# A change to a kernel

A Trainium2 kernel in raw Bass. Each change is traced through the code before it is run; then its result is given, and at the end why.

## The inputs

From the reference program:

~~~python
D_MODEL = 2048
BATCH = 1
SEQ = 256
DEPTH = 1
N_Q_HEADS = 16
N_KV_HEADS = 4
Q_GROUP = N_Q_HEADS // N_KV_HEADS
HEAD_DIM = 128
WINDOW = 128
BLOCK = 128
ATTN_WIDTH = N_Q_HEADS * HEAD_DIM
KV_WIDTH = N_KV_HEADS * HEAD_DIM
SSM_WIDTH = D_MODEL // 2
SSM_GROUP = 16
SSM_GROUPS = SSM_WIDTH // SSM_GROUP
SSM_STATE = 64
DT_MIN = 1e-3
DT_MAX = 1e-1
PEER_HEADS = 8
N_KEYS = 128
N_EXPERTS = N_KEYS * N_KEYS
PEER_QDIM = 256
PEER_HALF = PEER_QDIM // 2
PEER_TOPK = 16
PEER_TOKEN_BLOCK = 128
RMS_EPS = 1e-6
IN_WIDTH = ATTN_WIDTH + 2 * KV_WIDTH + SSM_WIDTH + 2 * D_MODEL
IN_SPLITS = (ATTN_WIDTH, ATTN_WIDTH + KV_WIDTH, ATTN_WIDTH + 2 * KV_WIDTH,
             ATTN_WIDTH + 2 * KV_WIDTH + SSM_WIDTH,
             ATTN_WIDTH + 2 * KV_WIDTH + SSM_WIDTH + D_MODEL)
MIX_WIDTH = D_MODEL
ATTN_WIDTH_2 = MIX_WIDTH // 2
REC_WIDTH = MIX_WIDTH - ATTN_WIDTH_2
N_ATTN_HEADS = 8
V_HEAD_DIM = ATTN_WIDTH_2 // N_ATTN_HEADS
QK_NOPE_DIM = 128
QK_ROPE_DIM = 64
Q_BLOCK = 128
def setup_inputs(seed=0):
    out = dict(first_inputs(seed))
    for name, value in second_inputs(seed + 1).items():
        if name != "x":
            out[name + "_2"] = value
    return out
def setup_inputs(seed=0):
    import zlib
    import numpy as np
    out = dict(_drawn_inputs(seed))
    spreads = {}
    factors = {'mix_norm_g': 3.569,
     'q_norm_g': 6.414,
     'k_norm_g': 6.442,
     'attn_sink': 3.943,
     'ssm_a_re': 64.0,
     'q_norm_g_2': 2.703,
     'k_head_norm_g_2': 2.68,
     'b_rgate_2': 6.192,
     'b_igate_2': 2.901,
     'ffn_norm_g_2': 7.547,
     'ssm_b_re': 2.902,
     'ssm_b_im': 2.893,
     'ssm_c_re': 2.805,
     'ssm_c_im': 2.923,
     'ffn_norm_g': 4.398,
     'conv_b_2': 3.257,
     'attn_out_norm_g_2': 2.903,
     'rec_out_norm_g_2': 2.909}
    for name, (base, spread) in spreads.items():
        noise = np.random.default_rng([zlib.crc32(name.encode()), seed]).standard_normal(out[name].shape)
        drawn = base * np.exp(spread * noise) if base else spread * noise
        out[name] = __import__('jax').numpy.asarray(drawn.astype(out[name].dtype))
    for name, factor in factors.items():
        out[name] = (out[name] * factor).astype(out[name].dtype)
    return out
~~~

## The kernel

This version passes the check below. Parts that the changes do not touch are left out, as marked.

~~~python
from contextlib import ExitStack
import numpy as np
import concourse.bass as bass
from concourse import mybir
F32 = mybir.dt.float32
I32 = mybir.dt.int32
U32 = mybir.dt.uint32
ALU = mybir.AluOpType
ACT = mybir.ActivationFunctionType
AX = mybir.AxisListType.X
ds = bass.ds
P = 128
T = 256
NT = T // P
D = 2048
KD = D // P
SLOTS = 8
SLOT = 2048
# ... lines 19 to 22 left out
HUGE = 1e30
NQ, NKV, HD, WINDOW = 16, 4, 128, 128
GQ = NQ // NKV
SSM_W = 1024
SSM_K = SSM_W // P
# ... lines 28 to 34 stand in the diff
W_C = Q_LORA + KV_LORA + ROPE
# ... lines 36 to 41 left out
R_U, R_QKV, R_GATE, R_GLU, R_AO, R_WO, R_PQ = 0, 1, 4, 8, 10, 12, 14
R_IN2, R_MID, R_WO2, R_PQ2 = 16, 19, 20, 22
# ... lines 44 to 46 left out
class Steps:
    def __init__(self, eng, sem):
        self.eng, self.sem, self.n = eng, sem, 0
    def add(self, ins):
        ins.then_inc(self.sem, 1)
        self.n += 1
        return self.n
    def wait(self, upto=None):
        upto = self.n if upto is None else upto
        if upto:
            self.eng.wait_ge(self.sem, upto)
    def link(self, ins):
        self.add(ins)
        self.wait()
    def clear(self):
# ... lines 62 to 67 stand in the diff
        def sb(name, cols, dt=F32):
            return ctx.enter_context(nc.sbuf_tensor(name, [P, cols], dt))
        def sem(name):
            return ctx.enter_context(nc.semaphore(name))
        wring = sb("wring", SLOTS * SLOT)
        big = sb("big", SLOTS * SLOT)
        xs = sb("xs", NT * D)
# ... lines 75 to 81 stand in the diff
        h = hs[:, :].rearrange("p (t c) -> p t c", t=NT)
        hT = ht[:, :].rearrange("p (k n) -> p k n", k=KD)
# ... lines 84 to 87 left out
        ident = cn[:, 0:128]
        iota_t = cn[:, 128:384]
# ... lines 90 to 93 left out
        sink = cn[:, 562:578]
        nsink = cn[:, 578:594]
        ssm_d = cn[:, 594:602]
        stat = cn[:, 602:634]
# ... lines 98 to 103 stand in the diff
        mb = psum[6:8]
        x_loaded = sem("x_loaded")
        small_loaded = sem("small_loaded")
        wfull = [sem(f"wfull{b}") for b in range(SLOTS)]
        wused = [sem(f"wused{b}") for b in range(SLOTS)]
# ... lines 109 to 113 left out
        h_ready = sem("h_ready")
# ... lines 115 to 161 left out
        sk_evac = sem("key_scores_evacuated")
# ... lines 163 to 172 stand in the diff
        par_ready = sem("par_ready")
# ... lines 174 to 207 left out
        turn_over = sem("turn_over")
        gain = sc[:, 0:D]
        def cut(base, sizes):
            at, res = base, []
            for n in sizes:
                res.append((at, at + n))
                at += n
            return res
# ... lines 216 to 243 left out
        glu_sg = big[:, 14336:15360].rearrange("p (t c) -> p t c", t=NT)
        q_bank, k_bank, pt_bank, o_bank = tb, mb[0], tb[0], tb[1]
        UA = NT * GQ
# ... lines 247 to 258 stand in the diff
        q2 = big[:, 5760:8832].rearrange("p (t h c) -> p t h c", t=NT, h=NH2)
        kv2 = big[:, 8832:12928].rearrange("p (t h c) -> p t h c", t=NT, h=NH2)
        cT = big[:, 12928:14464].rearrange("p (k n) -> p k n", k=6)
        g_cq, g_ckv = big[:, 14464:14976], big[:, 14976:15232]
# ... lines 263 to 265 left out
        rnd = big[:, 15778:15906].rearrange("p (j t c) -> p j t c", j=2, t=NT)
# ... lines 267 to 313 left out
        def _(sp):
# ... lines 315 to 324 left out
            for t in range(NT):
                sp.dma_start(x[:, t, :], a["x"][0, t * P:(t + 1) * P, :]).then_inc(x_loaded, 16)
# ... lines 327 to 331 left out
            with sp.Fori(0, 2) as i:
                for b in range(SLOTS):
                    w = w_ga if b % 4 < 2 else w_gb
                    k = (b % 2) * KS
                    fill(b, w[:, k:k + KS, ds(i * 1024 + (b // 4) * 512, 512)], i + R_GLU)
            with sp.Fori(0, 2) as i:
                fill_round(w_ao, i + R_AO, i * 1024)
            with sp.Fori(0, 2) as i:
# ... lines 340 to 345 stand in the diff
                    lo, hi = ((0, 512), (512, W_C))[g] if r == 0 else (W_C + (2 * r - 2 + g) * 512,
# ... lines 347 to 352 left out
            sp.wait_ge(wused[7], R_MID)
            sp.sem_inc(wfull[7], 16)
            for r, k0 in ((0, 8), (1, 0)):
                for b in range(SLOTS):
                    k = k0 + (b % 2) * KS
# ... lines 358 to 372 stand in the diff
                                      pattern=[[-1, P]], channel_multiplier=1))
            st.link(pool.iota(iota_t, pattern=[[1, T]], base=0, channel_multiplier=0,
                             allow_small_or_imprecise_dtypes=True))
            for half in range(2):
                rows = slice(64 * half, 64 * half + 64)
# ... lines 378 to 383 left out
            st.wait()
            pool.sem_inc(consts_ready, 1)
# ... lines 386 to 397 left out
            pool.sem_inc(dist_ready, 1)
            pool.wait_ge(dist_ready, 2)
            for sign in (1, -1):
# ... lines 401 to 422 stand in the diff
                    np.float32(ROPE_THETA) ** np.float32(-i / np.float32(ROPE // 2)))))
            st.wait()
            pool.sem_inc(inv_ready, 1)
            pool.wait_ge(qk2_msq, 1)
            st.link(pool.memset(causal, 0.0))
            for lo in (0, 2 * P):
                st.link(pool.affine_select(out=causal[:, lo:lo + P], in_=causal[:, lo:lo + P], compare_op=ALU.is_ge,
# ... lines 430 to 437 stand in the diff
                g, per = b // 4, kt // KS
                if b % per == 0 and used is not None:
# ... lines 440 to 442 left out
                for kk in range(KS):
                    k = (b % per) * KS + kk
                    for t in range(NT):
                        mm = pe.matmul(dense_bank[2 * pair + t][:, 0:w_cols], lhs[:, k, t * P:(t + 1) * P],
                                       wslot[:, b, kk * w_cols:(kk + 1) * w_cols], start=(k == 0),
                                       stop=(k == kt - 1))
                mm.then_inc(wused[b], 1)
# ... lines 450 to 608 left out
            def peer_scores(layer, r_pq, b_pq):
# ... lines 610 to 615 left out
                for n in range(4):
                    if n >= 2:
                        pe.wait_ge(keys_evac, 4 * layer + n - 1)
                    for j in range(4):
                        i = n * 4 + j
                        tr = pe.transpose(tb[n % 2][:, j * P:(j + 1) * P], key_n[:, i // 2, i % 2, :], ident)
                    tr.then_inc(keys_t, 1)
                pe.wait_ge(keys_evac, 4 * layer + 4)
                for g in range(2):
                    pe.wait_ge(pair_evac[g], 2 * b_pq + 4)
                for n in range(8):
                    if n >= 2:
                        pe.wait_ge(sk_evac, 8 * layer + n - 1)
                    for j in range(4):
                        t, i = n // 4, (n % 4) * 4 + j
# ... lines 631 to 637 stand in the diff
                for hh in range(NH2):
                    if hh >= 2:
                        pe.wait_ge(gate_act, 2 * (hh - 1))
                    for g in range(2):
                        mm = pe.matmul(mb[hh % 2][:, g * T:(g + 1) * T], w_gates[:, g, hh, :], xcT[:, hh, :],
                                       start=(g == 0), stop=True, skip_group_check=True)
                    mm.then_inc(gate_mm, 1)
            pe.wait_ge(par_loaded, 16 * 7)
            pe.transpose(mb[0][:, 0:80], par_rows, ident[0:80, 0:80]).then_inc(par_t, 1)
# ... lines 647 to 693 left out
            with pe.Fori(0, NH2 // 2) as i2:
# ... lines 695 to 711 left out
                for e in range(2):
# ... lines 713 to 716 left out
                    tr.then_inc(pt2_done, 1)
                for e in range(2):
# ... lines 719 to 721 left out
                    for n, (t, key) in enumerate(((0, 0), (1, 0), (1, 1))):
                        mm = pe.matmul(dense_bank[e][:, t * P:(t + 1) * P], head_v[e][:, key, :],
                                       prob2T[e][:, n * P:(n + 1) * P], start=(n == 0), stop=(n != 1),
                                       skip_group_check=True)
                    mm.then_inc(o2_done, 1)
            for b in (6, 7):
                dense_slot(b, R_WO2, hT[:, 8:16, :], 2 * B_WO2 + 2, kt=8)
            branch_sums(att_sq, 2)
            pe.wait_ge(mixed_ready, 2)
# ... lines 731 to 736 stand in the diff
            def norm_rms(m):
# ... lines 738 to 860 left out
            def peer_head(layer, g, keys, r_pq, gain_after):
# ... lines 862 to 867 left out
                with act.Fori(0, 2) as i:
                    for g in range(2):
                        act.wait_ge(wused[4 * g + 3], i + r_pq + 1)
# ... lines 871 to 874 left out
                for n in range(4):
                    act.wait_ge(keys_t, 4 * layer + n + 1)
                    act.activation(keyT[:, n * 4:(n + 1) * 4, :].rearrange("p j c -> p (j c)"), tb[n % 2][:, :],
                                   ACT.Copy).then_inc(keys_evac, 1)
                for n in range(8):
                    act.wait_ge(sk_done, 8 * layer + n + 1)
                    act.activation(kscore[:, n * 512:(n + 1) * 512], mb[n % 2][:, :], ACT.Copy).then_inc(sk_evac, 1)
            def peer_soft(u, b):
# ... lines 883 to 904 stand in the diff
            act.dma_start(gain, a["mix_norm_g_2"][0].partition_broadcast(P)).then_inc(gain_loaded, 16)
            rows = 0
            for name in ("conv_w_2", "conv_b_2", "b_rgate_2", "b_igate_2", "lru_lambda_2", "attn_out_norm_g_2",
                         "rec_out_norm_g_2"):
                src = (a[name][0].rearrange("j (k p) -> (j k) p", p=P) if name == "conv_w_2"
                       else a[name][0].rearrange("(k p) -> k p", p=P))
                n = src.shape[0]
                act.dma_start(par_rows[rows:rows + n, :], src).then_inc(par_loaded, 16)
# ... lines 913 to 1023 left out
        def _(v):
            st = Steps(v, dve)
            v.sem_inc(bu_used, 2)
            v.sem_inc(de_ready, 2)
            v.sem_inc(y_evac, 1)
# ... lines 1029 to 1036 stand in the diff
                                                   stat[:, t:t + 1]))
                    v.tensor_scalar(stat[:, 2 + t:3 + t], stat[:, t:t + 1], 1.0 / D, EPS, ALU.mult,
                                    ALU.add).then_inc(msq_ready, 1)
                v.wait_ge(gain_loaded, 16 * (m + 1))
                for t in range(NT):
                    v.wait_ge(rms_ready, 2 * m + t + 1)
                    st.link(v.reciprocal(stat[:, 6 + t:7 + t], stat[:, 4 + t:5 + t]))
                    v.scalar_tensor_tensor(h[:, t, :], x[:, t, :], stat[:, 6 + t:7 + t], gain, ALU.mult,
                                           ALU.mult).then_inc(h_ready, 1)
# ... lines 1046 to 1094 left out
            def ssm_tile(k):
# ... lines 1096 to 1117 left out
                for s in range(8):
# ... lines 1119 to 1144 left out
                    st.wait(z3)
# ... lines 1146 to 1150 left out
                kk = ds(k, 1)
                v.scalar_tensor_tensor(yT[:, kk, :].rearrange("p a n -> p (a n)"),
                                       uT[:, kk, :].rearrange("p a n -> p (a n)"), ssm_d[:, kk],
                                       tb[1][:, 0:T], ALU.mult, ALU.add).then_inc(y_evac, 1)
                v.wait_ge(y_evac, k + 2)
                v.sem_inc(turn_over, 1)
# ... lines 1157 to 1162 stand in the diff
            v.scalar_tensor_tensor(dist, dist, -1.0, dist, ALU.mult, ALU.max).then_inc(dist_ready, 1)
# ... lines 1164 to 1167 left out
            st.wait()
# ... lines 1169 to 1228 left out
            with v.Fori(0, 2) as i:
                for g in range(2):
# ... lines 1231 to 1239 left out
                    st.wait()
                v.sem_inc(turn_over, 1)
                st.clear()
            v.sem_inc(merged_ready, 2)
            def add_to_x(r):
                with v.Fori(0, 2) as i:
                    for g in range(2):
                        v.wait_ge(wused[4 * g + 3], i + r + 1)
                        for t in range(NT):
                            xc = x[:, t, ds(i * 1024 + g * 512, 512)]
                            v.tensor_tensor(xc, dense_bank[2 * g + t][:, :], xc, ALU.add).then_inc(pair_evac[g], 1)
            add_to_x(R_WO)
# ... lines 1252 to 1272 stand in the diff
                pos = usub(rPU)
                st.link(v.max(top[:, 0:8], cand))
                st.add(v.max_index(pos[:, 0:8], top[:, 0:8], cand))
                st.link(v.match_replace(sub(rCB), top[:, 0:8], cand, -HUGE))
# ... lines 1277 to 1346 stand in the diff
            norm(2)
# ... lines 1348 to 1353 left out
            st.wait()
# ... lines 1355 to 1535 left out
            v.sem_inc(x_ready, 8)
            norm(3)
            peer_units(1)
def kernel(**inputs):
# ... lines 1540 to 1549 stand in the diff
    got = run_bass_kernel_spmd(nc, [arrays], core_ids=[0]).results
    return np.asarray(got[0]["out0"])
~~~

## The check

Each version is built for the chip and then run in the instruction-level simulator with its race detector on. The run must end, and the outputs must be finite and agree with the reference within bounds. A version can fail by a data race, a semaphore race, a deadlock, NaN or inf, wrong values, a read of memory that it has not written, or a refusal by the build. The simulator fills memory that was never written with NaN and refuses most reads of bytes that still belong to an earlier tile.

## Change 1, to the kernel above

~~~diff
--- before.py
+++ after.py
@@ -28,7 +28,13 @@
 PAIRS = 4
 NKEY, TOPK, PH = 128, 16, 8
 UNITS = NT * PH
-GROUNDS = 2 * TOPK // SLOTS
+TOK_G = P // TOPK
+GRP = P // TOK_G
+RING = 8
+GATHERS = 2 * UNITS * TOPK
+DENSE = 32
+DENSE_E = DENSE * NKEY
+SKIP = 32768
 Q_LORA, KV_LORA, ROPE, NH2 = 512, 256, 64, 8
 NOPE = 128
 QKD = NOPE + ROPE
@@ -62,6 +68,19 @@
         self.wait()
         self.eng.sem_clear(self.sem)
         self.n = 0
+def down_place(u, k):
+    return TOPK + (u - 1) * 2 * TOPK + 2 * k + 1 if u else k
+def up_place(u, g):
+    return TOPK + u * 2 * TOPK + 2 * g if u < UNITS - 1 else GATHERS - TOPK + g
+def quarter_at(n):
+    return min(4 + n * 8 // 7, 4 * DENSE)
+FIRST_UP = 150
+def gate_batch_at(n):
+    if 113 <= n < 129:
+        return n - 113
+    return n - 133 + 16 if 133 <= n < 149 else None
+def up_part_at(n):
+    return min(max(n - FIRST_UP, 0) * 8 // 7, 4 * DENSE)
 def two_blocks(nc, a, out):
     ctx = ExitStack()
     with ctx:
@@ -75,7 +94,7 @@
         hs = sb("hs", NT * D)
         ht = sb("ht", KD * T)
         sc = sb("sc", 7168)
-        cn = sb("cn", 860)
+        cn = sb("cn", 912)
         wslot = wring[:, :].rearrange("p (s c) -> p s c", s=SLOTS)
         gslot = big[:, :].rearrange("p (s c) -> p s c", s=SLOTS)
         x = xs[:, :].rearrange("p (t c) -> p t c", t=NT)
@@ -98,6 +117,10 @@
         iota16 = cn[:, 128:144]
         ones_c = cn[:, 636:637]
         par = cn[:, 640:752]
+        tok_mod = cn[:, 752:760]
+        tok_div = cn[:, 760:776]
+        col_mask = cn[:, 776:904].rearrange("p (r c) -> p r c", r=4)
+        row_a = cn[:, 904:912]
         psum = [ctx.enter_context(nc.psum_tensor(f"bank{i}", [P, 512], F32)) for i in range(8)]
         dense_bank = psum[0:4]
         tb = psum[4:6]
@@ -163,10 +186,30 @@
         topk_v = sem("topk_values")
         topk_e = sem("topk_exp")
         stage_ready = sem("indices_ready")
-        gfull = [sem(f"gfull{b}") for b in range(SLOTS)]
-        gused = [sem(f"gused{b}") for b in range(SLOTS)]
-        gathers_issued = sem("gathers_issued")
+        spread_ready = sem("indices_spread")
+        turned = sem("indices_turned")
+        stage_t_ready = sem("indices_by_row_ready")
+        row_full = [sem(f"row_full{b}") for b in range(RING)]
+        dots_done = sem("expert_dots")
+        up_used = sem("up_rows_used")
         gelu_ready = sem("gelu_ready")
+        wrep_ready = sem("weights_spread")
+        v_done = sem("weights_turned")
+        stat_ready = sem("weight_blocks_ready")
+        acc_used = sem("row_sums_used")
+        sdn_full = [sem(f"dense_down_full{b}") for b in range(2)]
+        sdn_used = sem("dense_down_used")
+        sup_full = [sem(f"dense_up_full{b}") for b in range(2)]
+        sup_used = sem("dense_up_used")
+        dd_evac = sem("dense_down_evacuated")
+        du_evac = sem("dense_up_evacuated")
+        sel_done = sem("selections_transposed")
+        sel_ready = sem("selections_ready")
+        hot_ready = sem("one_hots_ready")
+        gate_done = sem("dense_gates_done")
+        gate_evac = sem("dense_gates_evacuated")
+        x_rows = sem("x_with_gathered_experts")
+        x_dense = sem("x_with_dense_experts")
         out_done = sem("out_done")
         par_loaded = sem("par_loaded")
         par_t = sem("par_transposed")
@@ -247,12 +290,24 @@
         pqT = big[:, 0:4096].rearrange("p (k n) -> p k n", k=KD)
         key_n = big[:, 4096:6144].rearrange("p (h s c) -> p h s c", h=PH, s=2)
         keyT = big[:, 6144:8192].rearrange("p (j c) -> p j c", j=KD)
-        kscore = ht[:, :]
-        (rW1, rW2, rCA, rCB, rO1, rO2, rV, rIF, rTP, rPF, rIS, rAC, rGE, rWT, rGT, rSS) = cut(
-            0, [256, 256, 256, 256, 256, 256, 32, 32, 32, 32, 32, 32, 32, 32, 32, 8])
+        kscore = wring[:, 8192:12288]
+        dense_w = wring[:, 0:DENSE * T].rearrange("p (r n) -> p r n", r=DENSE)
+        sdn = wring[:, 12288:16384].rearrange("p (b c) -> p b c", b=2)
+        sup = wring[:, 12288:16384].rearrange("p (b r c) -> p b r c", b=2, r=4)
+        hot_b = wring[:, 8192:9216].rearrange("p (n c) -> p n c", n=8)
+        hot_a = wring[:, 9216:9216 + 8 * DENSE].rearrange("p (n c) -> p n c", n=8)
+        (rW2, rCA, rCB, rV, rIF, rTP, rPF, rIU, rPU, rP2, rIX, rIM, rGT, rSS, rAC, rGE, rWT, rWR, rDI2, rUI, rGM, rTM,
+         rSL, rBL, rDO) = cut(0, [256, 256, 256, 32, 32, 32, 32, 32, 16, 32, 16, 16, 32, 8, 32, 32, 16, 128, 256, 256,
+                                  256, 768, 768, 1024, 2048])
+        assert rDO[1] <= 7168
         sub = lambda r: sc[:, r[0]:r[1]]
         usub = lambda r: sc[:, r[0]:r[1]].bitcast(U32)
-        rIU, rPU, rP2, rST = cut(3000, [32, 16, 32, 32])
+        d_idx, u_idx, gate_m = usub(rDI2), usub(rUI), sub(rGM)
+        tok_sel = sub(rTM).rearrange("p (t a n) -> p t a n", t=NT, a=3)
+        selT = sub(rSL).rearrange("p (t a n) -> p t a n", t=NT, a=3)
+        w_blocks = sub(rBL).rearrange("p (b g c) -> p b g c", b=2, g=GRP)
+        dot_out = sub(rDO)
+        acc_bank, dense_out, turn_bank, gate_bank = psum[0:4], psum[4:6], psum[6], psum[7]
         c2 = big[:, 0:2 * W_C].rearrange("p (t c) -> p t c", t=NT)
         xrT = big[:, 1664:3712].rearrange("p (k n) -> p k n", k=8)
         ygT = big[:, 3712:5760].rearrange("p (k n) -> p k n", k=8)
@@ -340,6 +395,23 @@
                 fill_round(w_out, i + R_WO, i * 1024)
             with sp.Fori(0, 2) as i:
                 fill_round(w_pq, i + R_PQ, i * 1024)
+            def dense_experts(layer, r_pq, down_t, up_t):
+                for r in range(DENSE):
+                    b, n = r % 2, layer * DENSE + r
+                    if r < 2:
+                        sp.wait_ge(wused[6 + b], r_pq + 2)
+                    else:
+                        sp.wait_ge(sdn_used, n - 1)
+                    sp.dma_start(sdn[:, b, :], down_t[r]).then_inc(sdn_full[b], 16)
+                for m in range(DENSE):
+                    b, n = m % 2, layer * DENSE + m
+                    if m < 2:
+                        sp.wait_ge(sdn_used, (layer + 1) * DENSE)
+                    else:
+                        sp.wait_ge(sup_used, n - 1)
+                    sp.dma_start(sup[:, b].rearrange("p r c -> p (r c)"), up_t[m]).then_inc(sup_full[b], 16)
+                sp.wait_ge(sup_used, DENSE * (layer + 1))
+            dense_experts(0, R_PQ, a["dense_down"], a["dense_up"])
             for r in range(3):
                 for b in range(SLOTS):
                     k, g = (b % 4) * KS, b // 4
@@ -358,15 +430,21 @@
                     fill(b, w_out2[:, k:k + KS, (b // 2) * 512:(b // 2 + 1) * 512], R_WO2 + r)
             with sp.Fori(0, 2) as i:
                 fill_round(w_pq2, i + R_PQ2, i * 1024)
-            for t in range(NT):
-                sp.wait_ge(gused[7], (UNITS + (t + 1) * PH) * GROUNDS + 1)
-                sp.dma_start(out[0, t * P:(t + 1) * P, :], x[:, t, :]).then_inc(out_done, 16)
-            sp.wait_ge(out_done, 16 * NT)
+            dense_experts(1, R_PQ2, a["dense_down_2"], a["dense_up_2"])
+            sp.wait_ge(x_dense, 16)
+            sp.wait_ge(x_rows, 48)
+            sp.dma_start(out[0, 0:P, :], x[:, 0, :]).then_inc(out_done, 16)
+            for j in range(4):
+                sp.wait_ge(x_rows, 48 + 4 * (j + 1))
+                sp.dma_start(out[0, P + 32 * j:P + 32 * j + 32, :],
+                             x[32 * j:32 * j + 32, 1, :]).then_inc(out_done, 16)
+            sp.wait_ge(out_done, 16 * 5)
         @block.gpsimd
         def _(pool):
             st = Steps(pool, pls)
             st.add(pool.memset(ident, 0.0))
             st.add(pool.memset(cn[:, 384:546], 0.0))
+            st.add(pool.memset(big[:, 16128:16384], 0.0))
             st.add(pool.memset(ones_c, 1.0))
             st.wait()
             st.add(pool.affine_select(out=ident, in_=ident, compare_op=ALU.not_equal, fill=1.0, base=0,
@@ -401,22 +479,40 @@
                 st.link(pool.affine_select(out=dist, in_=dist, compare_op=ALU.is_ge, fill=HUGE, base=WINDOW,
                                            pattern=[[-sign * P, NT], [sign, T]], channel_multiplier=-sign))
             pool.sem_inc(dist_ready, 1)
-            def gathers(unit0, down, up):
-                for b in range(2):
-                    pool.wait_ge(stage_ready, unit0 + b + 1)
-                    for kk in range(2 * TOPK):
-                        slot, j = kk % SLOTS, kk % TOPK
-                        pool.wait_ge(gused[slot], (unit0 + b) * GROUNDS + kk // SLOTS + 1)
-                        pool.sem_inc(gathers_issued, 1)
-                        table = down if kk < TOPK else up
-                        pool.indirect_dma_start(
-                            out=gslot[:, slot, :], out_offset=None, in_=table[0],
-                            in_offset=bass.IndirectOffsetOnAxis(
-                                ap=usub(rST)[:, b * TOPK + j:b * TOPK + j + 1], axis=0),
-                        ).then_inc(gfull[slot], 16)
+            def slot_free(layer, m):
+                m -= RING
+                if m < 0:
+                    return
+                if m < TOPK:
+                    pool.wait_ge(dots_done, layer * UNITS * TOPK + m + 1)
+                elif m >= GATHERS - TOPK:
+                    pool.wait_ge(up_used, layer * UNITS * GRP + m - (GATHERS - TOPK) + (UNITS - 1) * GRP + 1)
+                elif (m - TOPK) % 2 == 0:
+                    pool.wait_ge(up_used, layer * UNITS * GRP + (m - TOPK) // 2 + 1)
+                else:
+                    pool.wait_ge(dots_done, layer * UNITS * TOPK + TOPK + (m - TOPK) // 2 + 1)
+            def fetch(layer, m, table, index):
+                slot_free(layer, m)
+                pool.indirect_dma_start(
+                    out=gslot[:, m % RING, :], out_offset=None, in_=table[0],
+                    in_offset=bass.IndirectOffsetOnAxis(ap=index, axis=0),
+                    bounds_check=NKEY * NKEY - 1, oob_is_err=False).then_inc(row_full[m % RING], 16)
+            def gathers(layer, down, up):
+                base = layer * UNITS
+                for u in range(UNITS + 1):
+                    for k in range(TOPK):
+                        if u:
+                            if k == 0:
+                                pool.wait_ge(stage_t_ready, base + u)
+                            i = (u - 1) * GRP + k
+                            fetch(layer, up_place(u - 1, k), up, u_idx[:, i:i + 1])
+                        if u < UNITS:
+                            if k == 0:
+                                pool.wait_ge(stage_ready, base + u + 1)
+                            i = u * TOPK + k
+                            fetch(layer, down_place(u, k), down, d_idx[:, i:i + 1])
             pool.wait_ge(sk_evac, 8)
-            with pool.Fori(0, UNITS // 2) as i:
-                gathers(i * 2, a["peer_down"], a["peer_up"])
+            gathers(0, a["peer_down"], a["peer_up"])
             pool.wait_ge(x_ready, 16)
             for i in range(ROPE // 2):
                 st.add(pool.memset(inv_freq[:, i:i + 1], float(
@@ -430,8 +526,7 @@
                                            fill=-HUGE, base=0, pattern=[[-1, P]], channel_multiplier=1))
             pool.sem_inc(causal_ready, 1)
             pool.wait_ge(sk_evac, 16)
-            with pool.Fori(0, UNITS // 2) as i:
-                gathers(i * 2 + UNITS, a["peer_u_2"], a["peer_v_2"])
+            gathers(1, a["peer_u_2"], a["peer_v_2"])
         @block.tensor
         def _(pe):
             def dense_slot(b, r, lhs, used, kt=KD, w_cols=512):
@@ -631,7 +726,94 @@
                         mm = pe.matmul(mb[n % 2][:, j * P:(j + 1) * P], pqT[:, i, t * P:(t + 1) * P],
                                        keyT[:, i, :], start=True, stop=True)
                     mm.then_inc(sk_done, 1)
+            def down_quarter(layer, i):
+                r, part = divmod(i, 4)
+                bank = dense_out[r // 2 % 2]
+                if part == 0:
+                    pe.wait_ge(sdn_full[r % 2], 16 * (layer * (DENSE // 2) + r // 2 + 1))
+                    if r % 2 == 0 and r >= 4:
+                        pe.wait_ge(dd_evac, layer * (DENSE // 2) + r // 2 - 1)
+                for k in range(4 * part, 4 * part + 4):
+                    mm = pe.matmul(bank[:, (r % 2) * T:(r % 2 + 1) * T], sdn[:, r % 2, k * P:(k + 1) * P], hT[:, k, :],
+                                   start=(k == 0), stop=(k == KD - 1), skip_group_check=True)
+                if part == 3:
+                    mm.then_inc(sdn_used, 1)
+            def up_part(layer, i):
+                c, r = divmod(i, DENSE)
+                m = i // 4
+                if i == 0:
+                    pe.wait_ge(dd_evac, (layer + 1) * (DENSE // 2))
+                    pe.wait_ge(gate_evac, (layer + 1) * GRP)
+                if r == 0 and c:
+                    pe.wait_ge(du_evac, 8 * layer + 2 * c)
+                if r % 4 == 0:
+                    pe.wait_ge(sup_full[m % 2], 16 * (layer * (DENSE // 2) + m // 2 + 1))
+                for t in range(NT):
+                    mm = pe.matmul(dense_out[t][:, :], dense_w[:, r, t * P:(t + 1) * P], sup[:, m % 2, r % 4, :],
+                                   start=(r == 0), stop=(r == DENSE - 1))
+                if r % 4 == 3:
+                    mm.then_inc(sup_used, 1)
+            def turn_indices(n):
+                pe.wait_ge(spread_ready, n + 1)
+                pe.matmul(turn_bank[:, 0:GRP], sub(rCA)[:, 0:P], tok_div, start=True, stop=True).then_inc(turned, 1)
+            def turn_weights(n):
+                pe.wait_ge(wrep_ready, n + 1)
+                pe.matmul(turn_bank[:, GRP:2 * GRP], sub(rWR), tok_div, start=True, stop=True).then_inc(v_done, 1)
+            def turn_selections(layer, t):
+                pe.wait_ge(stage_t_ready, layer * UNITS + (t + 1) * PH)
+                if t:
+                    pe.wait_ge(gate_evac, layer * GRP + GRP // 2)
+                for j in range(3):
+                    tr = pe.transpose(gate_bank[:, j * P:(j + 1) * P], tok_sel[:, t, j, :], ident)
+                tr.then_inc(sel_done, 1)
+            def dense_gates(layer, hb):
+                n = layer * 2 * GRP + hb
+                pe.wait_ge(hot_ready, n + 1)
+                if hb % GRP == 0:
+                    pe.wait_ge(sel_ready, layer * NT + hb // GRP + 1)
+                if n and n % 2 == 0:
+                    pe.wait_ge(gate_evac, n // 2)
+                for j in range(8):
+                    c = (hb % 2 * 8 + j) * DENSE
+                    mm = pe.matmul(gate_bank[:, c:c + DENSE], hot_b[:, j, :], hot_a[:, j, :], start=True, stop=True)
+                mm.then_inc(gate_done, 1)
+            def row_sums(layer, u, g):
+                m, j = up_place(u, g), g // 4
+                if g == 0:
+                    pe.wait_ge(stat_ready, layer * UNITS + u + 1)
+                if u == PH and g % 4 == 0:
+                    pe.wait_ge(acc_used, 32 * layer + 4 * (j + 1))
+                pe.wait_ge(row_full[m % RING], 16 * (layer * (GATHERS // RING) + m // RING + 1))
+                for q in range(4):
+                    mm = pe.matmul(acc_bank[j][32 * q:32 * q + 32, :], w_blocks[:, u % 2, g, :],
+                                   gslot[:, m % RING, q * 512:(q + 1) * 512], start=(u % PH == 0 and g % 4 == 0),
+                                   stop=(u % PH == PH - 1 and g % 4 == 3), skip_group_check=True)
+                mm.then_inc(up_used, 1)
+            def expert_products(layer):
+                base = layer * UNITS
+                pe.wait_ge(sk_evac, 8 * (layer + 1))
+                for i in range(quarter_at(0)):
+                    down_quarter(layer, i)
+                turn_indices(base)
+                for u in range(UNITS + 1):
+                    for g in range(GRP):
+                        n = u * GRP + g
+                        if u and g == 0:
+                            turn_weights(base + u - 1)
+                        if gate_batch_at(n) is not None:
+                            dense_gates(layer, gate_batch_at(n))
+                        if g % 8 == 7 and 2 * u + 1 + g // 8 < UNITS:
+                            turn_indices(base + 2 * u + 1 + g // 8)
+                        if n in (98, 131):
+                            turn_selections(layer, int(n == 131))
+                        if u:
+                            row_sums(layer, u - 1, g)
+                        for i in range(quarter_at(n), quarter_at(n + 1)):
+                            down_quarter(layer, i)
+                        for i in range(up_part_at(n), up_part_at(n + 1)):
+                            up_part(layer, i)
             peer_scores(0, R_PQ, B_PQ)
+            expert_products(0)
             def lru_gates():
                 pe.wait_ge(gates_loaded, 32)
                 pe.wait_ge(xc_ready, 1)
@@ -731,6 +913,7 @@
             for b in range(SLOTS):
                 dense_slot(b, R_WO2 + 1, hT, 2 * B_WO2 + 4 + (b // 4) * 2, kt=8)
             peer_scores(1, R_PQ2, B_PQ2)
+            expert_products(1)
         @block.scalar
         def _(act):
             st = Steps(act, acs)
@@ -883,22 +1066,25 @@
                 act.wait_ge(topk_v, u + 1)
                 act.activation(sub(rGT)[:, b * TOPK:(b + 1) * TOPK], sub(rTP)[:, b * TOPK:(b + 1) * TOPK], ACT.Exp,
                                bias=sub(rSS)[:, b:b + 1], accum_out=sub(rSS)[:, 2 + b:3 + b]).then_inc(topk_e, 1)
-            def peer_gelu(u, b):
-                act.wait_ge(gused[7], u * GROUNDS + 3)
+            def dense_gelu(layer, p):
+                act.wait_ge(sdn_used, layer * DENSE + 2 * p + 2)
+                act.activation(dense_w[:, 2 * p:2 * p + 2, :].rearrange("p r n -> p (r n)"), dense_out[p % 2][:, :],
+                               ACT.Gelu).then_inc(dd_evac, 1)
+            def row_gelu(n, b):
+                act.wait_ge(dots_done, (n + 1) * TOPK)
                 act.activation(sub(rGE)[:, b * TOPK:(b + 1) * TOPK], sub(rAC)[:, b * TOPK:(b + 1) * TOPK],
                                ACT.Gelu).then_inc(gelu_ready, 1)
             def peer_units(layer):
                 base = layer * UNITS
                 peer_soft(base, 0)
-                with act.Fori(0, UNITS // 2 - 1) as i:
-                    peer_gelu(i * 2 + base, 0)
-                    peer_soft(i * 2 + base + 1, 1)
-                    peer_gelu(i * 2 + base + 1, 1)
-                    peer_soft(i * 2 + base + 2, 0)
-                last = base + UNITS - 2
-                peer_gelu(last, 0)
-                peer_soft(last + 1, 1)
-                peer_gelu(last + 1, 1)
+                for u in range(UNITS):
+                    for k in range(TOPK):
+                        n, ahead = u * TOPK + k, 2 * u + 1 + k // 8
+                        if k % 8 == 4 and ahead < UNITS:
+                            peer_soft(base + ahead, ahead % 2)
+                        for p in range(max(quarter_at(n - 2), 0) // 8, max(quarter_at(n - 1), 0) // 8):
+                            dense_gelu(layer, p)
+                    row_gelu(base + u, u % 2)
             peer_head(0, a["ffn_norm_g"][0], (a["peer_sub_keys_1"][0], a["peer_sub_keys_2"][0]), R_PQ, 8)
             peer_units(0)
             act.wait_ge(x_ready, 16)
@@ -1029,8 +1215,6 @@
             v.sem_inc(nmax_ready, 2)
             v.sem_inc(o_evac, 2)
             v.sem_inc(glu_used, 2)
-            for b in range(SLOTS):
-                v.sem_inc(gused[b], 1)
             def norm(m):
                 for t in range(NT):
                     st.link(v.tensor_tensor_reduce(h[:, t, :], x[:, t, :], x[:, t, :], 1.0, 0.0, ALU.mult, ALU.add,
@@ -1157,6 +1341,13 @@
                 st.clear()
             st.clear()
             v.wait_ge(consts_ready, 1)
+            st.add(v.tensor_reduce(tok_mod, ident.rearrange("p (g i) -> p i g", i=TOK_G), AX, ALU.add))
+            st.add(v.tensor_reduce(tok_div, ident.rearrange("p (g i) -> p g i", i=TOK_G), AX, ALU.add))
+            st.add(v.tensor_reduce(row_a, ident.rearrange("p (i k) -> p i k", k=TOPK), AX, ALU.add))
+            st.link(v.memset(cn[:, 776:904], 0.0))
+            for r in range(4):
+                st.add(v.tensor_copy(col_mask[:, r, TOK_G * r:TOK_G * (r + 1)], row_a))
+            st.clear()
             with v.Fori(0, SSM_K) as k:
                 ssm_tile(k)
             v.wait_ge(dist_ready, 1)
@@ -1252,21 +1443,19 @@
             for g in range(2):
                 v.wait_ge(pair_evac[g], 2 * B_PQ)
             v.sem_inc(x_ready, 8)
-            def choose(unit, b, base):
-                w1, w2 = sub(rW1), sub(rW2)
+            def choose_keys(u, s):
+                val, iu = sub(rV), usub(rIU)
+                src, alt = kscore[:, u * 256 + s * P:u * 256 + (s + 1) * P], sub(rW2)[:, s * P:(s + 1) * P]
+                c = 16 * s
+                st.link(v.max(val[:, c:c + 8], src))
+                st.add(v.max_index(iu[:, c:c + 8], val[:, c:c + 8], src))
+                st.link(v.match_replace(alt, val[:, c:c + 8], src, -HUGE))
+                st.link(v.max(val[:, c + 8:c + 16], alt))
+                st.link(v.max_index(iu[:, c + 8:c + 16], val[:, c + 8:c + 16], alt))
+            def choose_pairs(u):
                 val, cand = sub(rV), sub(rCA)
-                iu = usub(rIU)
-                st.link(v.tensor_copy(w1, kscore[:, ds((unit - base) * 256, 256)]))
-                for s in range(2):
-                    src, alt = w1[:, s * P:(s + 1) * P], w2[:, s * P:(s + 1) * P]
-                    c = 16 * s
-                    st.link(v.max(val[:, c:c + 8], src))
-                    st.add(v.max_index(iu[:, c:c + 8], val[:, c:c + 8], src))
-                    st.link(v.match_replace(alt, val[:, c:c + 8], src, -HUGE))
-                    st.link(v.max(val[:, c + 8:c + 16], alt))
-                    st.add(v.max_index(iu[:, c + 8:c + 16], val[:, c + 8:c + 16], alt))
+                b = u % 2
                 c3 = cand.rearrange("p (a b) -> p a b", a=TOPK)
-                st.wait()
                 st.link(v.tensor_tensor(c3, val[:, 0:16].unsqueeze(2).broadcast_to([P, 16, 16]),
                                         val[:, 16:32].unsqueeze(1).broadcast_to([P, 16, 16]), ALU.add))
                 top = sub(rTP)[:, b * TOPK:(b + 1) * TOPK]
@@ -1277,70 +1466,151 @@
                 st.link(v.max(top[:, 8:16], sub(rCB)))
                 v.tensor_scalar(sub(rSS)[:, b:b + 1], top[:, 0:1], -1.0, None, ALU.mult).then_inc(topk_v, 1)
                 st.link(v.max_index(pos[:, 8:16], top[:, 8:16], sub(rCB)))
-                p2 = usub(rP2)
+            def decode(unit, u):
+                b, t, hd = u % 2, u // PH, u % PH
+                iu, p2, pos = usub(rIU), usub(rP2), usub(rPU)
+                cols = slice(hd * TOPK, (hd + 1) * TOPK)
+                mine = slice(u * TOPK, (u + 1) * TOPK)
                 st.add(v.tensor_scalar(p2[:, 0:16], pos, 4, None, ALU.logical_shift_right))
                 st.add(v.tensor_scalar(p2[:, 16:32], pos, 15, None, ALU.bitwise_and))
                 st.link(v.tensor_copy(sub(rIF), iu))
                 st.link(v.tensor_copy(sub(rPF), p2))
                 for s in range(2):
-                    hot = sub((rO1, rO2)[s]).rearrange("p (a b) -> p a b", a=TOPK)
+                    hot = sub((rW2, rCB)[s]).rearrange("p (a b) -> p a b", a=TOPK)
                     st.link(v.tensor_tensor(
                         hot, sub(rPF)[:, 16 * s:16 * s + 16].unsqueeze(2).broadcast_to([P, 16, 16]),
                         iota16.unsqueeze(1).broadcast_to([P, 16, 16]), ALU.is_equal))
                     st.link(v.tensor_tensor(
                         hot, hot, sub(rIF)[:, 16 * s:16 * s + 16].unsqueeze(1).broadcast_to([P, 16, 16]), ALU.mult))
-                    st.link(v.tensor_reduce(sub(rIS)[:, 16 * s:16 * s + 16], hot, AX, ALU.add))
-                v.scalar_tensor_tensor(usub(rST)[:, b * TOPK:(b + 1) * TOPK], sub(rIS)[:, 0:16], float(NKEY),
-                                       sub(rIS)[:, 16:32], ALU.mult, ALU.add).then_inc(stage_ready, 1)
+                    st.link(v.tensor_reduce(tok_sel[:, t, s, cols], hot, AX, ALU.add))
+                st.link(v.scalar_tensor_tensor(sub(rIX), tok_sel[:, t, 0, cols], float(NKEY), tok_sel[:, t, 1, cols],
+                                               ALU.mult, ALU.add))
+                st.link(v.tensor_scalar(sub(rIM), sub(rIX), float(DENSE_E), float(SKIP), ALU.is_lt, ALU.mult))
+                st.link(v.tensor_tensor(sub(rIM), sub(rIM), sub(rIX), ALU.add))
+                v.tensor_copy(d_idx[:, mine], sub(rIM)).then_inc(stage_ready, 1)
+                v.tensor_tensor(sub(rCA)[:, 0:P].rearrange("p (i k) -> p i k", i=TOK_G),
+                                sub(rIM).unsqueeze(1).broadcast_to([P, TOK_G, TOPK]),
+                                tok_mod.unsqueeze(2).broadcast_to([P, TOK_G, TOPK]),
+                                ALU.mult).then_inc(spread_ready, 1)
                 v.wait_ge(topk_e, unit + 1)
                 st.link(v.reciprocal(sub(rSS)[:, 4 + b:5 + b], sub(rSS)[:, 2 + b:3 + b]))
-                gt = sub(rGT)[:, b * TOPK:(b + 1) * TOPK]
-                st.link(v.tensor_scalar(gt, gt, sub(rSS)[:, 4 + b:5 + b], None, ALU.mult))
-            def unit_down(unit, b, t):
-                for kk in range(TOPK):
-                    slot = kk % SLOTS
-                    v.wait_ge(gfull[slot], (unit * GROUNDS + kk // SLOTS) * 16 + 16)
-                    v.tensor_tensor_reduce(gslot[:, slot, :], gslot[:, slot, :], h[:, t, :], 1.0, 0.0, ALU.mult,
-                                           ALU.add, sub(rAC)[:, b * TOPK + kk:b * TOPK + kk + 1]
-                                           ).then_inc(gused[slot], 1)
-            def unit_up(unit, b, t):
-                v.wait_ge(gelu_ready, unit + 1)
-                wt = sub(rWT)[:, b * TOPK:(b + 1) * TOPK]
-                st.link(v.tensor_tensor(wt, sub(rGT)[:, b * TOPK:(b + 1) * TOPK],
+                gate = tok_sel[:, t, 2, cols]
+                st.link(v.tensor_scalar(gate, sub(rGT)[:, b * TOPK:(b + 1) * TOPK], sub(rSS)[:, 4 + b:5 + b], None,
+                                        ALU.mult))
+                st.link(v.scalar_tensor_tensor(gate_m[:, mine], sub(rIX), float(DENSE_E), gate, ALU.is_ge, ALU.mult))
+            def collect(unit, u):
+                v.wait_ge(turned, unit + 1)
+                v.tensor_copy(u_idx[:, u * GRP:(u + 1) * GRP], turn_bank[:, 0:GRP]).then_inc(stage_t_ready, 1)
+            def row_dot(layer, u, k):
+                m, n = down_place(u, k), (layer * UNITS + u) * TOPK + k
+                if n:
+                    v.wait_ge(dots_done, n)
+                v.wait_ge(row_full[m % RING], 16 * (layer * (GATHERS // RING) + m // RING + 1))
+                i = u % 2 * TOPK + k
+                v.tensor_tensor_reduce(dot_out, gslot[:, m % RING, :], h[:, u // PH, :], 1.0, 0.0, ALU.mult, ALU.add,
+                                       sub(rAC)[:, i:i + 1]).then_inc(dots_done, 1)
+            def spread_weights(n, u):
+                b = u % 2
+                v.wait_ge(gelu_ready, n + 1)
+                st.link(v.tensor_tensor(sub(rWT), gate_m[:, u * TOPK:(u + 1) * TOPK],
                                         sub(rGE)[:, b * TOPK:(b + 1) * TOPK], ALU.mult))
-                for kk in range(TOPK):
-                    slot = kk % SLOTS
-                    rnd = unit * GROUNDS + 2 + kk // SLOTS
-                    v.wait_ge(gfull[slot], rnd * 16 + 16)
-                    if kk:
-                        prev = (kk - 1) % SLOTS
-                        v.wait_ge(gused[prev], unit * GROUNDS + 2 + (kk - 1) // SLOTS + 2)
-                    v.scalar_tensor_tensor(x[:, t, :], gslot[:, slot, :], wt[:, kk:kk + 1], x[:, t, :], ALU.mult,
-                                           ALU.add).then_inc(gused[slot], 1)
-                v.wait_ge(gused[SLOTS - 1], unit * GROUNDS + 5)
-                v.sem_inc(turn_over, 1)
+                v.tensor_tensor(sub(rWR).rearrange("p (i k) -> p i k", i=TOK_G),
+                                sub(rWT).unsqueeze(1).broadcast_to([P, TOK_G, TOPK]),
+                                tok_mod.unsqueeze(2).broadcast_to([P, TOK_G, TOPK]),
+                                ALU.mult).then_inc(wrep_ready, 1)
+            def weight_blocks(n, u):
+                if n >= 2:
+                    v.wait_ge(up_used, (n - 1) * GRP)
+                v.wait_ge(v_done, n + 1)
+                v.tensor_tensor(
+                    w_blocks[:, u % 2].rearrange("p (q r) c -> p q r c", q=4),
+                    turn_bank[:, GRP:2 * GRP].rearrange("p (q r) -> p q r", q=4).unsqueeze(3)
+                    .broadcast_to([P, 4, 4, 32]),
+                    col_mask.unsqueeze(1).broadcast_to([P, 4, 4, 32]), ALU.mult).then_inc(stat_ready, 1)
+            def add_row_sums(layer, t, j):
+                rows = slice(32 * j, 32 * j + 32)
+                v.wait_ge(up_used, (layer * UNITS + t * PH + PH - 1) * GRP + 4 * j + 4)
+                for q in range(4):
+                    xc = x[rows, t, q * 512:(q + 1) * 512]
+                    v.tensor_tensor(xc, acc_bank[j][32 * q:32 * q + 32, :], xc, ALU.add).then_inc(acc_used, 1)
+                v.wait_ge(acc_used, 4 * (layer * 8 + t * 4 + j + 1))
+                v.sem_inc(x_rows, 4)
+            def add_dense(layer, c):
+                v.wait_ge(sup_used, layer * DENSE + (c + 1) * (DENSE // 4))
+                for t in range(NT):
+                    xc = x[:, t, c * 512:(c + 1) * 512]
+                    v.tensor_tensor(xc, dense_out[t][:, :], xc, ALU.add).then_inc(du_evac, 1)
+                v.wait_ge(du_evac, 8 * layer + 2 * c + 2)
+                v.sem_inc(x_dense, 2)
+            def take_selections(layer, t):
+                v.wait_ge(sel_done, layer * NT + t + 1)
+                v.tensor_copy(selT[:, t].rearrange("p a n -> p (a n)"), gate_bank[:, 0:3 * P]).then_inc(sel_ready, 1)
+            def one_hots(layer, hb):
+                n = layer * 2 * GRP + hb
+                t, c = hb // GRP, hb % GRP * 8
+                i1, i2, gate = (selT[:, t, j, c:c + 8].unsqueeze(2) for j in range(3))
+                v.wait_ge(sel_ready, layer * NT + t + 1)
+                if n:
+                    v.wait_ge(gate_done, n)
+                st.add(v.tensor_tensor(hot_a, i1.broadcast_to([P, 8, DENSE]),
+                                       iota_t[:, 0:DENSE].unsqueeze(1).broadcast_to([P, 8, DENSE]), ALU.is_equal))
+                st.link(v.tensor_tensor(hot_b, i2.broadcast_to([P, 8, P]),
+                                        iota_t[:, 0:P].unsqueeze(1).broadcast_to([P, 8, P]), ALU.is_equal))
+                v.tensor_tensor(hot_a, hot_a, gate.broadcast_to([P, 8, DENSE]), ALU.mult).then_inc(hot_ready, 1)
+            def take_gates(layer, b):
+                v.wait_ge(gate_done, 2 * (layer * GRP + b + 1))
+                if b == 0:
+                    v.wait_ge(dd_evac, (layer + 1) * (DENSE // 2))
+                w = dense_w[:, :, b * 16:(b + 1) * 16].rearrange("p r n -> p n r")
+                v.tensor_tensor(w, gate_bank[:, 0:16 * DENSE].rearrange("p (n r) -> p n r", r=DENSE), w,
+                                ALU.mult).then_inc(gate_evac, 1)
             def peer_units(layer):
                 base = layer * UNITS
                 v.wait_ge(sk_evac, 8 * layer + 1)
-                choose(base, 0, base)
+                v.wait_ge(h_ready, 4 * (layer + 1))
+                choose_keys(0, 0)
+                choose_keys(0, 1)
+                choose_pairs(0)
+                decode(base, 0)
+                collect(base, 0)
                 v.wait_ge(sk_evac, 8 * (layer + 1))
-                st.clear()
-                for t in range(NT):
-                    pairs = PH // 2 - (t == NT - 1)
-                    first = base + t * PH
-                    with v.Fori(0, pairs) as i:
-                        for b in range(2):
-                            unit = i * 2 + (first + b)
-                            unit_down(unit, b, t)
-                            choose(unit + 1, 1 - b, base)
-                            unit_up(unit, b, t)
-                        st.clear()
-                last = base + UNITS - 2
-                unit_down(last, 0, NT - 1)
-                choose(last + 1, 1, base)
-                unit_up(last, 0, NT - 1)
-                unit_down(last + 1, 1, NT - 1)
-                unit_up(last + 1, 1, NT - 1)
+                for u in range(UNITS + 1):
+                    for k in range(TOPK):
+                        n = u * TOPK + k
+                        if u < UNITS:
+                            row_dot(layer, u, k)
+                        if u and k == 0:
+                            weight_blocks(base + u - 1, u - 1)
+                        ahead, part = 2 * u + 1 + k // 8, k % 8
+                        if ahead < UNITS:
+                            if part in (0, 2):
+                                choose_keys(ahead, part // 2)
+                            elif part == 4:
+                                choose_pairs(ahead)
+                            elif part == 6:
+                                decode(base + ahead, ahead)
+                        if part == 0 and n and ahead - 1 < UNITS:
+                            collect(base + ahead - 1, ahead - 1)
+                        if n in (99, 132):
+                            take_selections(layer, int(n == 132))
+                        hb = gate_batch_at(n - 1)
+                        if hb is not None and hb % 2:
+                            take_gates(layer, hb // 2)
+                        if gate_batch_at(n) is not None:
+                            one_hots(layer, gate_batch_at(n))
+                        if u in (PH, UNITS) and k % 4 == 0 and k:
+                            add_row_sums(layer, u // PH - 1, k // 4 - 1)
+                        if u == PH + 1 and k == 0:
+                            add_row_sums(layer, 0, 3)
+                        for c in range(4):
+                            if up_part_at(n - 1) < DENSE * (c + 1) <= up_part_at(n):
+                                add_dense(layer, c)
+                    if u < UNITS:
+                        spread_weights(base + u, u)
+                    st.clear()
+                add_row_sums(layer, 1, 3)
+                v.wait_ge(x_rows, 32 * (layer + 1))
+                v.wait_ge(x_dense, 8 * (layer + 1))
             norm(1)
             peer_units(0)
             v.sem_inc(x_ready, 8)
@@ -1540,10 +1810,17 @@
     import concourse.bacc as _bacc
     from concourse.bass_utils import run_bass_kernel_spmd
     nc = _bacc.Bacc("TRN2", target_bir_lowering=False, num_devices=1)
-    arrays = {"in_" + name: np.asarray(value) for name, value in inputs.items()}
+    given = {name: np.asarray(value) for name, value in inputs.items()}
+    for tail, down, up in (("", "peer_down", "peer_up"), ("_2", "peer_u_2", "peer_v_2")):
+        d, u = (given[name][0, :DENSE_E] for name in (down, up))
+        given["dense_down" + tail] = np.ascontiguousarray(
+            d.reshape(DENSE, NKEY, KD, P).transpose(0, 3, 2, 1)).reshape(DENSE, P, D)
+        given["dense_up" + tail] = np.ascontiguousarray(
+            u.reshape(DENSE // 4, 4, NKEY, 4, 512).transpose(3, 0, 2, 1, 4)).reshape(DENSE, P, D)
+    arrays = {"in_" + name: value for name, value in given.items()}
     ins = {name: nc.dram_tensor("in_" + name, arrays["in_" + name].shape,
                                 mybir.dt.from_np(arrays["in_" + name].dtype), kind="ExternalInput").ap()
-           for name in inputs}
+           for name in given}
     y = nc.dram_tensor("out0", (1, T, D), F32, kind="ExternalOutput").ap()
     two_blocks(nc, ins, y)
     nc.compile()
~~~

### Trace

1. Inventory, in diff order.
- Constants: gather ring of 8, DENSE=32 key rows (4096 experts), schedule functions.
- `cn` grows 860 to 912, holding tok_mod, tok_div, col_mask, row_a.
- Semaphores: gfull/gused replaced by row_full, dots_done, up_used and about twenty more.
- `kscore` moves to wring 8192:12288. dense_w, sdn, sup and hots sit in wring; scratch `sc` is recut. Banks: acc 0-3, dense_out 4-5, turn 6, gate 7.
- SP: `dense_experts`, new output stores. Pool: memset of big 16128:16384, bounded gathers.
- PE: `expert_products`. ACT: `dense_gelu`, `row_gelu`. DVE: constants, unit pieces, `peer_units`. Host: rearranged dense tables.

2. Space. The printed SBUF tensors: wring and big 65536 each, xs, hs, ht 16384 each, sc 28672, cn 912*4=3648. Sum 212544 bytes against about 212,800, so fewer than 300 remain. The `sc` cut has 25 names and 25 sizes; rDO ends at 6632, under the assert's 7168. Whether left-out lines use cn 752:860 cannot be read, so no verdict rests on it.

3. Gather order and slots. down_place(0,k)=0..15; for u=1, up is 16+2k and down 17+2k; the tail is 496+g, ending at 511. Pool issues exactly 0,1,...,511. For m=24, m-8=16 is even, so `up_used >= 1`, the use of up row 0. For m=25, 17 gives dots_done 17, the dot of u=1,k=0. For m=511, 503 gives up_used 240+7+1=248. `row_full` waits 16*(layer*64+m//8+1), and 512/8=64. Only one DMA per slot is in flight, so a full count cannot be mixed.

4. Skipped rows. Expert e<4096 becomes e+32768, past `bounds_check`, so the slot keeps old bytes. Can these be NaN? Later rounds leave finite table rows. Before the first, big holds earlier block data, and `pool.memset(big[:, 16128:16384], 0.0)` fills a tail; the other writers are partly left out. Finite stale data yields a finite dot, then `gate_m` contributes zero through `ALU.is_ge, ALU.mult`.

5. Index turn. CA[(i,k)] = IM[p,k]*(p%8==i); multiplied by tok_div it gives out[(i,k),g]=IM[8g+i,k]. col_mask puts token i of r=g%4 at column 8r+i, so acc_bank[g//4] row 32q+c is token 32j+c, chunk q. `add_row_sums` reads exactly that. Its inputs may start in different quadrants, but one is PSUM; the Trainium skill's VectorE hang condition concerns two SBUF tensor inputs.

6. Bank 6: can PE write columns 0:16 while DVE reads 16:32? At u=1, PE runs turn_weights(0), then row_sums(0,0) waits `stat_ready`, incremented by weight_blocks. turn_indices(3) at g=7 waits spread_ready 4, from decode(3) at DVE k=6, which follows collect(2) at k=0. collect(2) itself follows weight_blocks(0), which waited v_done, so PE has finished. DVE is strict FIFO per the Trainium skill's PSUM page. At g=15, turn_indices(4) waits decode at k=14, after collect(3) at k=8. No overlap arises.

7. rCA is both candidates and spread operand. choose_pairs(2u+2) at k=12 rewrites it after collect(2u+1) at k=8 waited `turned`. rWR is rewritten by spread_weights(u) after weight_blocks(u-1) waited v_done. w_blocks has two halves guarded by up_used (n-1)*16. rAC and rGE are guarded by gelu_ready and dots_done.

8. Dense down. sdn takes slots 6,7 after wused 16 (R_PQ+2). Reload r waits sdn_used r-1, past r-2. Two r share a bank in halves: the second start clears bits, not data, and the first half is already complete. r=4 waits dd_evac 1 before rewriting bank 4. All quarters finish at PE n=108; ACT reaches the last pair at n=110.

9. Gates. turn_selections(0) at n=98, read at 99. hb 0..15 run at n=113..128, 16..31 at 133..148. An even batch waits gate_evac n/2, incremented by take_gates earlier in the same DVE step than one_hots. take_gates(0) at n=115 also waits dd_evac 16. Selection 1 at n=131 waits gate_evac 8, done at 129. Columns (hb%2*8+j)*32 fill 512; tokens 16b match dense_w. hot_b overlays kscore units 0-3, whose last DVE read was long before n=113.

10. Up. First part at n=150 waits gate_evac 16; take_gates(15) is at DVE n=149. Chunk 0 reaches 32 at n=178; PE's part 32 at n=178 waits du_evac 2, supplied by add_dense(0). Chunk 3 ends at n=262, within 271. The host transpose (3,0,2,1,4) gives m=c*8+r//4, as PE's `m = i // 4` reads it. SP refills wring only after sup_used 32, which follows every dense_w and hot read.

11. Cycle check. DVE dot n in the interleaved phase needs up rows about four steps back; PE step n needs ACT pairs roughly five steps back, and those need DVE work no later than that. turn_weights at 16u needs row_gelu(u-1), which needs the dots of u-1. peer_soft at k=4 precedes decode at k=6 and follows choose_pairs at k=4. Each dependency points to earlier work or to DVE work that precedes its PE use, so none loops.

12. Accumulators. row_sums(8,0) waits acc_used 4, given by add_row_sums(0,0) at n=132; g=12 waits 16, from u=9,k=0, n=144, before PE n=156. The starts cover separate quadrants. Final adds give x_rows 64; SP waits 48 and x_dense 16, then 52..64, out_done 80.

13. `choose_keys` overwrites gain at sc 0; `v.wait_ge(h_ready, 4 * (layer + 1))` closes that hazard. The next gain DMA waits x_ready 16, after all row and dense adds. Removed gathers_issued and per-unit turn_over increments have no printed waiter.

14. Weighing: no printed line yields a race, cycle or wrong index. The riskiest access is bank 6, shared by index and weight turns, closed by `stat_ready` and spread_ready. Residual risk lies in unseen users of cn 752:860 and iota_t, and stale ring contents. The forecast is a pass.

Verdict before the run: it passes the check (chance of passing: 70 in 100).

### Result

The version passed the check. It also gave the right result on a Trainium2 chip.

## Why change 1 passed

A near version failed with a data race:

~~~text
PsumBankConflict: PSUM bank conflict (core 0): PE WRITE(bank7) and the earlier DVE READ(bank7) both use PSUM bank 7, partitions 0-31, and nothing orders them: the earlier instruction is DVE instruction #2160 and engine PE is only synchronized with DVE instructions through #2157.
Prior Instruction I-17209 : DVE TensorTensor wait:S[dense_gates_done]>=16 out=[dt.float32@wring_set+112:[[16384, 128], [1, 16], [256, 32]]] in=[dt.float32@bank7_set:[[512, 128], [1, 512]], dt.float32@wring_set+112:[[16384, 128], [1, 16], [256, 32]]] op=AluOpType.mult  update:S[dense_gates_evacuated]++1
[cut]
~~~

From that version to this one:

~~~diff
--- before.py
+++ after.py
@@ -762,4 +762,6 @@
             def turn_selections(layer, t):
                 pe.wait_ge(stage_t_ready, layer * UNITS + (t + 1) * PH)
+                if t:
+                    pe.wait_ge(gate_evac, layer * GRP + GRP // 2)
                 for j in range(3):
                     tr = pe.transpose(gate_bank[:, j * P:(j + 1) * P], tok_sel[:, t, j, :], ident)
~~~

The place most exposed is PSUM bank 7. It holds the transposed selections and the dense gate products in turn. PE's second `turn_selections`, at n=131, overwrites columns that DVE's `take_gates` has just read.

In this version `pe.wait_ge(gate_evac, layer * GRP + GRP // 2)` asks for 8 in layer 0. That is the increment of `take_gates` b=7, which DVE runs at n=129, the last reader of the first half.

The near version lacks only that wait and its `if t:`. Its message names the DVE multiply waiting `dense_gates_done>=16`, which is 2*(7+1), so b=7. The PE writer is not named by instruction; by the differing lines it is likely the first transpose of t=1. `stage_t_ready` 16 comes from `collect` of unit 15 at DVE n=120, and `stat_ready` 8 from n=128. The latest DVE count that PE has waited for by then is `hot_ready` 16, which `dense_gates` of hb=15 needs; `one_hots` gives it later in n=128. All three precede n=129, so none orders the read. This fits PE being synchronized only through #2157 while the reader is #2160.

The rule is in the message, and the Trainium skill's PSUM page agrees: two engines on one bank and quadrant must be ordered. That page makes an overlap an error on the chip. The near version on a chip: not run.

The trace in hindsight. Step 9 decided it: "Selection 1 at n=131 waits gate_evac 8, done at 129" is the very line the near version lacked.

One clause of step 9 is false: "incremented by take_gates earlier in the same DVE step". For hb=16, at n=133, the needed count 8 comes from n=129, four steps before; the wait still holds.

Step 14 called bank 6 the riskiest access; the near version broke at bank 7.

The byte sum of 212544, gather order 0 to 511, n=108/110, 178 and 262, and the final counts recount correctly.

Step 4 leaned on left-out writers of `big`, and steps 2 and 14 left unseen users of `cn` 752:860 open. The pass settles these for the tested inputs.

To carry over. When one PSUM bank serves two alternating purposes, check for each PE write into it a wait that counts the last reader of the previous use; a wait on the readiness of the new operand may come from earlier DVE work.
